# A change to a kernel

A Trainium2 kernel in raw Bass for eight cores. Each change is traced through the code before it is run; then its result is given, and at the end why.

## The inputs

From the reference program:

~~~python
D_MODEL = 1024
BATCH = 8
SEQ = 2048
DEPTH = 4
DEC_BATCH = 128
DEC_SEQ = 1
PAST_LEN = 16384
PAGE_SIZE = 128
CONV_WIDTH = D_MODEL // 2
CONV_HEADS = 8
CONV_K = 3
SSM_WIDTH = D_MODEL // 2
SSM_GROUP = 16
SSM_GROUPS = SSM_WIDTH // SSM_GROUP
SSM_STATE = 64
_FF_RAW = (8 * D_MODEL + 2) // 3
D_FF = ((_FF_RAW + 255) // 256) * 256
N_IN = 3 * CONV_WIDTH + SSM_WIDTH + 2 * D_MODEL
RMS_EPS = 1e-6
DT_MIN = 1e-3
DT_MAX = 1e-1
kernel_name = "gated_conv_s5_hybrid_step"
def setup_inputs(seed: int = 0) -> dict:
    key = jax.random.key(seed)
    ks = jax.random.split(key, 32)
    f32 = jnp.float32
    nrm = lambda k, s, sc: jax.random.normal(k, s, f32) * sc
    lam_im_base = jnp.pi * jnp.arange(SSM_STATE, dtype=f32)
    return {
        "x_prompt": nrm(ks[0], (BATCH, SEQ, D_MODEL), 1.0),
        "x_sample": nrm(ks[1], (DEC_BATCH, DEC_SEQ, D_MODEL), 1.0),
        "state_conv": nrm(ks[2], (DEPTH, DEC_BATCH, CONV_K - 1, CONV_WIDTH), 1.0),
        "state_ssm_re": nrm(ks[3], (DEPTH, DEC_BATCH, SSM_GROUPS, SSM_STATE), 0.5),
        "state_ssm_im": nrm(ks[4], (DEPTH, DEC_BATCH, SSM_GROUPS, SSM_STATE), 0.5),
        "norm1_g": 1.0 + nrm(ks[5], (DEPTH, D_MODEL), 0.02),
        "w_in": nrm(ks[6], (DEPTH, D_MODEL, N_IN), D_MODEL ** -0.5),
        "conv_w": nrm(ks[7], (DEPTH, CONV_K, CONV_WIDTH), CONV_K ** -0.5),
        "conv_b": nrm(ks[8], (DEPTH, CONV_WIDTH), 0.01),
        "ssm_lam_re": -0.5 + nrm(ks[9], (DEPTH, SSM_GROUPS, SSM_STATE), 0.01),
        "ssm_lam_im": lam_im_base + nrm(ks[10], (DEPTH, SSM_GROUPS, SSM_STATE), 0.01),
        "ssm_log_dt": jax.random.uniform(ks[11], (DEPTH, SSM_GROUPS), f32,
                                         math.log(DT_MIN), math.log(DT_MAX)),
        "ssm_b_re": nrm(ks[12], (DEPTH, SSM_GROUPS, SSM_STATE, SSM_GROUP), (2 * SSM_GROUP) ** -0.5),
        "ssm_b_im": nrm(ks[13], (DEPTH, SSM_GROUPS, SSM_STATE, SSM_GROUP), (2 * SSM_GROUP) ** -0.5),
        "ssm_c_re": nrm(ks[14], (DEPTH, SSM_GROUPS, SSM_GROUP, SSM_STATE), SSM_STATE ** -0.5),
        "ssm_c_im": nrm(ks[15], (DEPTH, SSM_GROUPS, SSM_GROUP, SSM_STATE), SSM_STATE ** -0.5),
        "ssm_d": nrm(ks[16], (DEPTH, SSM_WIDTH), 1.0),
        "w_glu": nrm(ks[17], (DEPTH, SSM_WIDTH, SSM_WIDTH), SSM_WIDTH ** -0.5),
        "b_glu": nrm(ks[18], (DEPTH, SSM_WIDTH), 0.01),
        "w_branch": nrm(ks[19], (DEPTH, CONV_WIDTH + SSM_WIDTH, D_MODEL), (D_MODEL // 2) ** -0.5),
        "w_out": nrm(ks[20], (DEPTH, D_MODEL, D_MODEL), (2 * DEPTH * D_MODEL) ** -0.5),
        "norm2_g": 1.0 + nrm(ks[21], (DEPTH, D_MODEL), 0.02),
        "w_gate_up": nrm(ks[22], (DEPTH, D_MODEL, 2 * D_FF), D_MODEL ** -0.5),
        "w_down": nrm(ks[23], (DEPTH, D_FF, D_MODEL), (2 * DEPTH * D_FF) ** -0.5),
        "final_g": 1.0 + nrm(ks[24], (D_MODEL,), 0.02),
    }
~~~

## The kernel

This version passes the check below. Parts that the changes do not touch are left out, as marked.

~~~python
import math
from contextlib import ExitStack
import numpy as np
import concourse.bass as bass
import concourse.mybir as mybir
from concourse.bass_utils import run_bass_kernel_spmd
F32 = mybir.dt.float32
BF16 = mybir.dt.bfloat16
ALU = mybir.AluOpType
AF = mybir.ActivationFunctionType
D = 1024
DEPTH = 4
NS = 16
# ... lines 14 to 16 left out
NCOL = 1040
# ... lines 18 to 20 left out
PTB = {"n1": 0, "n2": 32, "fg": 64, "cw": 72, "cb": 120, "bg": 136, "d": 152}
# ... lines 22 to 29 left out
def unit_table():
    u = []
    def win(tag, *c):
        u.append((tag, "w_in", 0, 8, list(c)))
    for f0 in range(2):
# ... lines 35 to 42 stand in the diff
    for j in range(8):
        if j % 2 == 0:
            u.append(("wb", "w_branch", 0, 8, [(128 * j, 256)]))
# ... lines 46 to 49 left out
    for (t0, nt) in FFN_PASSES:
# ... lines 51 to 57 left out
ULEN = [kt * sum(n for _, n in cols) for (_, _, _, kt, cols) in UNITS]
UOFF = [sum(ULEN[:i]) for i in range(NU)]
WLEN = sum(ULEN)
# ... lines 61 to 67 stand in the diff
    def mark(self, kind, *key, by=1):
        self.n[kind] = self.n.get(kind, 0) + by
        self.at[(kind,) + key] = self.n[kind]
        return self.sems[kind], by
# ... lines 72 to 74 left out
    def wait_ge(self, kind, *key):
        if self.counting:
            return
        v = self.counts.at[(kind,) + key]
        if self.seen.get(kind, 0) < v:
            self.seen[kind] = v
            self.eng.wait_ge(self.counts.sems[kind], v)
class Counting:
    def then_inc(self, sem, by):
        return self
    def wait_ge(self, sem, v):
        return self
# ... lines 87 to 92 left out
    def tensor_scalar(self, *a, **k):
        return self
# ... lines 95 to 98 left out
    def tensor_copy(self, *a, **k):
        return self
# ... lines 101 to 108 left out
    def dma_start(self, *a, **k):
        return self
def build():
    nc = bass.Bass("TRN2", target_bir_lowering=False, dynamic_dma_scratch_size=4096)
    def din(name, shape):
        return nc.dram_tensor(name, list(shape), F32, kind="ExternalInput").ap()
    def dout(name, shape):
        return nc.dram_tensor(name, list(shape), F32, kind="ExternalOutput").ap()
# ... lines 117 to 124 left out
    bch_in = din("bch", [DEPTH, 4, 32, 512])
# ... lines 126 to 132 left out
    chd = nc.dram_tensor("chd", [5, DEPTH, 4, 2, 2, 4, 64], F32, kind="Internal").ap()
    es = ExitStack()
    def sb(name, shape, dt=F32):
        return es.enter_context(nc.sbuf_tensor(name, list(shape), dt))
    X = sb("X", [128, 8, NCOL])
    H = sb("H", [128, 8, NCOL], BF16)
# ... lines 139 to 148 stand in the diff
    CAF = sb("CAF", [128, 2, 16, 9, 32], BF16)
    KF = sb("KF", [128, 16, 256], BF16)
    BXB = sb("BXB", [128, 2, 16, 32], BF16)
    PRS = sb("PRS", [128, 5, 512])
    AB = sb("AB", [128, 7, 64])
# ... lines 154 to 163 left out
    SNEW = sb("SNEW", [128, 2, 16, NS])
    SCV = sb("SCV", [128, 2, 4, NS])
    CINS = sb("CINS", [128, 4, NS])
# ... lines 167 to 175 stand in the diff
    mark = counts.mark
    state = {"counting": True}
    BANK = {}
    SLOT = {}
    UNIT_END = {}
    def bc(ap, dims, off=0):
        return bass.AP(ap.tensor, ap.offset + off, [list(ap.ap[0])] + [list(x) for x in dims])
    def pcol(name, idx):
        r = PTB[name] + idx
        return PT[:, r:r + 1]
# ... lines 186 to 189 left out
    def has_s(it):
        return it // DEPTH == SAMPLE_HALF
# ... lines 192 to 215 left out
    def tensor(e):
        W = Waits(e, counts, state["counting"])
        rel = {}
        st = {"u": 0, "banks": list(range(8)), "i": 0}
# ... lines 220 to 226 left out
        def unit(tag):
            i = st["u"]
            ui = i % NU
            assert UNITS[ui][0] == tag, (tag, UNITS[ui])
            st["u"] = i + 1
            slot = i % NSLOT
            W.wait_ge(f"w{slot}", i)
            kt = UNITS[ui][3]
            return i, RING[:, slot, 0:ULEN[ui]].rearrange("p (k c) -> p k c", k=kt), kt
# ... lines 236 to 244 left out
        def by_row(outs, n_id, b, c0, n, banks, mid=None):
# ... lines 246 to 259 left out
        def sums(n_id, b, c0, n, bk=None):
            bk = ring() if bk is None else take(bk)
            BANK["sum", n_id, b] = bk
            for kt in range(8):
                W.wait_ge("sq", n_id, b, kt)
                ins = e.matmul(PS[:, bk, 0:n], lhsT=ONESB[:], rhs=H[:, kt, c0:c0 + n], start=kt == 0, stop=kt == 7)
            ins.then_inc(*mark("sum", n_id, b))
            rel[bk] = ("rstd", n_id, b, 0)
        def kf_taps(it, r):
            bk = take(7)
            W.wait_ge("caf", it, 7, 1)
            W.wait_ge("bxb", it, 1)
            for i in range(2):
                q = 2 * r + i
                for ri in range(2):
                    for s4 in range(4):
                        ins = e.matmul(PS[32 * s4:32 * s4 + 32, bk, 256 * i + 32 * s4:256 * i + 256], lhsT=BXB[:, ri, q, :],
                                       rhs=CAF[:, ri, q, 0:8 - s4, :], start=i == 0 and ri == 0, stop=ri == 1,
                                       tile_position=(0, 32 * s4), skip_group_check=True)
            ins.then_inc(*mark("kfp", it, r))
            rel[bk] = ("kfd", it, r)
        H8 = [(k, k) for k in range(8)]
        def state_in(it, f):
# ... lines 283 to 297 left out
        def state_out(it, f):
            hb = f % 2
# ... lines 300 to 319 left out
        def sample_in(it):
            b = ring()
            BANK[it, "sb"] = b
            W.wait_ge("vs", it, 3)
            for q in range(16):
                for ri in range(2):
# ... lines 326 to 332 stand in the diff
                e.matmul(PS[:, 2, NS * q:NS * q + NS], lhsT=KF[:, q, 0:128], rhs=VS[:, q, :], start=q == 0, stop=False, skip_group_check=True)
            W.wait_ge("sstb", it)
            for q in range(16):
# ... lines 336 to 340 left out
        def conv_in(it, w, f, b, c0, n):
            W.wait_ge("h", 2 * it, b, 7)
            proj(w, 0, H, H8, c0, n, ("cin", it, f, b), it, "c", f, b)
            proj(w, 1, H, H8, c0, n, ("vcp", it, f, b), it, "v", f, b)
# ... lines 345 to 357 left out
        def mixer(it, first_sums):
            blks = blocks(it)
            nb = len(blks)
            wz = [unit("zu"), unit("zu")]
            wc = unit("cv")
            st["banks"] = [0, 1, 2, 3]
            for b, (c0, n) in enumerate(blks):
                by_row([(wz[f // 2], f % 2, (it, "u", f, b), ("ut", it, f, b)) for f in range(4)], 2 * it, b, c0, n, (4, 5, 6, 7),
                       first_sums if b == 0 else None)
                conv_in(it, wc, 0, b, c0, n)
# ... lines 368 to 387 stand in the diff
            wg = None
            for i, (j, b) in enumerate(ahead):
                if b == 0:
# ... lines 391 to 432 left out
        def ffn(it):
            blks = blocks(it)
            nb = len(blks)
            n_id = 2 * it + 1
# ... lines 437 to 440 left out
            for pi, (t0, nt) in enumerate(FFN_PASSES):
                k0 = 0
                if pi == 0:
                    ws = [unit("fgu"), unit("fgu")]
                    w2 = unit("fgu")
                    for b, (c0, n) in enumerate(blks):
# ... lines 447 to 454 stand in the diff
                    w = unit("fgu")
                    for b, (c0, n) in enumerate(blks):
                        gu(w, t, b, c0, n)
# ... lines 458 to 479 left out
        for b, (c0, n) in enumerate(blocks(0)):
# ... lines 481 to 483 left out
        for it in range(NIT):
            blks = blocks(it)
            nb = len(blks)
# ... lines 487 to 498 left out
    def scalar(e):
        W = Waits(e, counts, state["counting"])
        rel = {}
        def act(out, in_, func, **kw):
            return e.activation(out=out, in_=in_, func=func, **kw)
# ... lines 504 to 509 left out
        def norm(it, which, n_id, b, c0, n):
# ... lines 511 to 517 left out
            for kt in range(8):
# ... lines 519 to 525 left out
                act(H[:, kt, c0:c0 + n], X[:, kt, c0:c0 + n], AF.Square).then_inc(*mark("sq", n_id, b, kt))
            i = slot(b, ("fgx", it, b, 7) if which == "fg" else ("h", n_id, b, 7), "rstd", n_id, b)
            W.wait_ge("sum", n_id, b)
# ... lines 529 to 558 stand in the diff
            for s4 in range(3):
                h = slice(32 * s4, 32 * s4 + 32)
                act(KF[h, 2 * r:2 * r + 2, 32 * s4 + 32:128], PS[h, 7, :].rearrange("p (q c) -> p q c", q=2)[:, :, 32 * s4 + 32:128],
                    AF.Copy).then_inc(*mark("kfa", it, r, s4))
        def mixer(it):
            half, l = half_of(it)
            blks = blocks(it)
            nb = len(blks)
# ... lines 567 to 569 left out
            def v_copy(f, b, c0, n):
                i = slot(b, ("cin", it, f, b), it, "v", f, b)
                W.wait_ge("proj", it, "v", f, b)
                act(SCR[:, i, 0:n], PS[:, BANK[it, "v", f, b], 0:n], AF.Copy).then_inc(*mark("vcp", it, f, b))
            def taps_begin(f):
                i = 4 + 2 * (f % 2)
                slot(i, ("ya", it, f, nb - 1), it, "acc", f)
                slot(i + 1, ("ya", it, f, nb - 1), it, "acc+", f)
                acc = bass.AP(SCR[:].tensor, SCR[:, i, :].offset, [list(SCR[:].ap[0]), [1, NCOL]])
# ... lines 579 to 585 stand in the diff
                    W.wait_ge("ssm", it, f, "y", rg // 2)
                    for s4 in range(4):
                        src = PS[32 * s4:32 * s4 + 32, 2 + rg // 2, 256 * (rg % 2):256 * (rg % 2) + 256].rearrange("p (h k) -> p h k", h=2)
                        dst = bc(R[32 * rg:32 * rg + 32, YS + f, 128 * s4:128 * s4 + 1], [[512, 2], [1, 128]])
                        act(dst, src, AF.Gelu).then_inc(*mark("ys", it, f, rg, s4))
# ... lines 591 to 598 stand in the diff
                    act(at, PS[:, BANK[it, name, j, b], 0:n], AF.Sigmoid).then_inc(*mark("gate", it, j, b, g))
            for b, (c0, n) in enumerate(blks):
                for f in range(4):
# ... lines 602 to 619 stand in the diff
                if i == nb - 1:
                    gelu(2)
                    if has_s(it):
                        W.wait_ge("ssm", it, "sy")
# ... lines 624 to 637 left out
        def ffn(it):
            blks = blocks(it)
            nb = len(blks)
            st = {"k": 0, "step": 0}
            g = tables(it + 1) if it + 1 < NIT else None
            nxt = next(g) if g is not None else None
            def step():
# ... lines 645 to 649 left out
            def silu(t, b, c0, n):
                i = slot(st["k"] % 5 + 3, ("g", it, t, b), it, "silu", t, b)
                st["k"] += 1
                W.wait_ge("proj", it, "g", t, b)
                act(SCR[:, i, 0:n], PS[:, BANK[it, "g", t, b], 0:n], AF.Silu).then_inc(*mark("silu", it, t, b))
            for pi, (t0, nt) in enumerate(FFN_PASSES):
# ... lines 656 to 663 stand in the diff
                        silu(t, b, c0, n)
                        step()
# ... lines 666 to 687 left out
        for b, (c0, n) in enumerate(blocks(0)):
            norm(0, "n1", 0, b, c0, n)
        for it in range(NIT):
# ... lines 691 to 702 left out
    STEP = {}
    def vector(e):
        W = Waits(e, counts, state["counting"])
        st = {"v": 0}
        def tt(out, a, b, op):
            return e.tensor_tensor(out=out, in0=a, in1=b, op=op)
        def stt(out, a, s, b, op0, op1):
            return e.scalar_tensor_tensor(out=out, in0=a, scalar=s, in1=b, op0=op0, op1=op1)
        def own():
            st["v"] += 1
            return mark("v", st["v"])
        def done():
            W.wait_ge("v", st["v"])
        def norm(it, which, n_id, b, c0, n, kts=range(8)):
            half, l = half_of(it)
            i = SLOT["rstd", n_id, b]
            W.wait_ge("rstd", n_id, b, 1)
            name = {"n1": ("n1", l * 8), "n2": ("n2", l * 8), "fg": ("fg", 0)}[which]
            for kt in kts:
                xb = x_before(it, which, kt, b)
                if xb is not None:
                    W.wait_ge(*xb)
                dst = X if which == "fg" else H
                m = mark("fgx", it, b, kt) if which == "fg" else mark("h", n_id, b, kt)
                stt(dst[:, kt, c0:c0 + n], X[:, kt, c0:c0 + n], pcol(name[0], name[1] + kt), SCR[:, i, 0:n], ALU.mult, ALU.mult).then_inc(*m)
        def add_x(it, what, j, b, c0, n):
            W.wait_ge("proj", it, what, j, b)
            prev = {"wo": ("x", it - 1, "fd1", j, b), "fd0": ("x", it, "wo", j, b), "fd1": ("x", it, "fd0", j, b)}[what]
            if what == "wo" and it % DEPTH == 0:
                x_loaded(W, it // DEPTH, b, c0, n, j)
# ... lines 733 to 749 stand in the diff
            yield
            e.tensor_copy(TW[:, 1, :, 0:1], AB[:, 5, q0:q0 + 16].rearrange("p (q o) -> p q o", o=1)).then_inc(*own())
# ... lines 752 to 754 left out
            while n_ < 128:
# ... lines 756 to 774 left out
                tt(TW[:, 1, :, n_:2 * n_], z1, z2, ALU.add).then_inc(*(own() if n_ < 64 else mark("tw", it)))
                done()
# ... lines 777 to 847 stand in the diff
            for s4 in range(4):
                h = slice(32 * s4, 32 * s4 + 32)
                m = mark("kfd", it, r) if s4 == 3 else own()
                tt(KF[h, 2 * r:2 * r + 2, 32 * s4:32 * s4 + 32], PS[h, 7, :].rearrange("p (q c) -> p q c", q=2)[:, :, 32 * s4:32 * s4 + 32],
                   PRS[h, 3, :].rearrange("p (q c) -> p q c", q=16)[:, 2 * r:2 * r + 2, :], ALU.add).then_inc(*m)
        def mixer(it):
            half, l = half_of(it)
            blks = blocks(it)
# ... lines 856 to 898 stand in the diff
                W.wait_ge("tap", it, f)
                for b, (c0, n) in enumerate(blks):
                    W.wait_ge("proj", it, "zb", f, b)
                    tt(R[:, YA + f, c0:c0 + n], acc[:, c0:c0 + n], PS[:, BANK[it, "zb", f, b], 0:n], ALU.mult).then_inc(*mark("ya", it, f, b))
            def scan(f):
                hb = f % 2
# ... lines 905 to 923 left out
            def scan_rest(f):
                hb = f % 2
# ... lines 926 to 949 left out
                tt(HC[:, l, 0, qs], o1(v1[:, 0]), o1(v2[:, 0]), ALU.subtract).then_inc(*own())
                tt(HC[:, l, 1, qs], o1(v1[:, 1]), o1(v2[:, 1]), ALU.add).then_inc(*mark("scan", it, f, "end"))
            def sample_ssm():
                ar = bc(AB[:, 0, 16 * l:16 * l + 16], [[1, 16], [0, NS]])
                ai = bc(AB[:, 1, 16 * l:16 * l + 16], [[1, 16], [0, NS]])
                t1 = PRS[:, 0, 0:256].rearrange("p (q t) -> p q t", t=NS)
# ... lines 956 to 973 stand in the diff
                    W.wait_ge("ssm", it - 1, 3, "y", 1)
                for c in range(c0 // 128, min(c0 + n, 1024) // 128):
                    hs, s4 = c // 4, c % 4
                    for rg in range(4):
                        e.tensor_copy(V[32 * s4:32 * s4 + 32].rearrange("p (f r) h k -> p r f h k", f=4)[:, rg, :, hs],
                                      R[32 * rg:32 * rg + 32, UT:UT + 4, 128 * c:128 * c + 128]).then_inc(*mark("vu", it, c, rg))
                if c0 + n > 1024:
                    for rg in range(4):
                        e.tensor_copy(VS[96:128].rearrange("p (f r) t -> p r f t", f=4)[:, rg],
                                      R[32 * rg:32 * rg + 32, UT:UT + 4, 1024:1024 + NS]).then_inc(*mark("vs", it, rg))
            def merge(j, b, c0, n):
# ... lines 985 to 991 left out
                tt(R[:, MT[j], c0:c0 + n], ga, gs, ALU.add).then_inc(*mark("m", it, j, b))
            if it:
                W.wait_ge("tap", it - 1, 3)
            for b, (c0, n) in enumerate(blks):
# ... lines 996 to 1016 stand in the diff
            for b, (c0, n) in enumerate(blks):
                for mo in range(4):
# ... lines 1019 to 1026 left out
        def tail(it, what, which, n_it, n_id):
            blks = blocks(it)
            nb = len(blks)
            for b, (c0, n) in enumerate(blks):
# ... lines 1031 to 1035 left out
                else:
                    pc0, pn = blks[b - 1]
                    norm(n_it, which, n_id, b - 1, pc0, pn, range(0, 2))
                    add_x(it, what, TAILJ[2], b, c0, n)
# ... lines 1040 to 1046 stand in the diff
            st["step"] = 0
            g = tables(it + 1) if it + 1 < NIT else None
            def step():
# ... lines 1050 to 1053 left out
            def glu(t, t0, b, c0, n):
                i = SLOT[it, "silu", t, b]
                W.wait_ge("silu", it, t, b)
                W.wait_ge("proj", it, "up", t, b)
                tt(R[:, t - t0, c0:c0 + n], SCR[:, i, 0:n], PS[:, BANK[it, "up", t, b], 0:n], ALU.mult).then_inc(*mark("g", it, t, b))
            for pi, (t0, nt) in enumerate(FFN_PASSES):
# ... lines 1060 to 1067 stand in the diff
                        glu(t, t0, b, c0, n)
                        step()
                if pi == 1 and g is not None:
# ... lines 1071 to 1079 left out
        def parameters():
# ... lines 1081 to 1147 left out
            e.tensor_copy(TP[:, 0:8, :], PS[0:64, 5:7, :].rearrange("p b (z c) -> p (b z) c", z=4)).then_inc(*own())
            e.tensor_copy(TP[:, 8:10, :], PS[0:64, 7, 0:256].rearrange("p (z c) -> p z c", z=2)).then_inc(*mark("pv", "tp"))
        W.wait_ge("msk")
# ... lines 1151 to 1159 stand in the diff
            for j in range(4):
                if j % 2 == 0:
                    for b, (c0, n) in enumerate(blks):
# ... lines 1163 to 1174 left out
        W = Waits(e, counts, state["counting"])
# ... lines 1176 to 1196 left out
    def sync(e):
        W = Waits(e, counts, state["counting"])
# ... lines 1199 to 1204 left out
        def prep_loads(it):
            l = it % DEPTH
            stb = GS[:, 0].rearrange("p q (z x) -> p (q z) x", z=2).rearrange("p (z q) x -> p z (q x)", z=2)
            stc = GS[:, 1].rearrange("p q (z x) -> p (q z) x", z=2).rearrange("p (z q) x -> p z (q x)", z=2)
            if it:
# ... lines 1210 to 1230 stand in the diff
            l = it % DEPTH
            if l:
                W.wait_ge("snew", it - 1)
                W.wait_ge("sstb", it - 1)
                W.wait_ge("tap", it - 1, 3)
# ... lines 1236 to 1248 left out
        for b, (c0, n) in enumerate(blocks(0)):
            load_x(0, b, c0, n)
        W.wait_ge("pv", "tp")
        for z in range(10):
            m, ri = z // 2, z % 2
# ... lines 1254 to 1257 left out
        for it in range(NIT):
# ... lines 1259 to 1288 left out
    for _ in range(2):
# ... lines 1290 to 1303 left out
def kernel(**inp):
# ... lines 1305 to 1320 left out
    pt = f(np.concatenate([rows(inp["norm1_g"], 32), rows(inp["norm2_g"], 32), rows(inp["final_g"], 8), rows(inp["conv_w"], 48),
# ... lines 1322 to 1324 left out
    lam = f(np.stack([state(inp["ssm_lam_re"]), state(inp["ssm_lam_im"]), ldt], 0).transpose(3, 4, 0, 1, 2).reshape(128, 3, 64))
    bb = np.stack([f(inp["ssm_b_re"]), f(inp["ssm_b_im"])], 1).reshape(DEPTH, 2, 4, 4, 2, 64, 16)
    bst = f(bb.transpose(0, 4, 5, 1, 2, 3, 6).reshape(DEPTH, 128, 2, 256))
    bch = f(bb.transpose(0, 2, 4, 6, 1, 3, 5).reshape(DEPTH, 4, 32, 512))
    cc = np.stack([f(inp["ssm_c_re"]), f(inp["ssm_c_im"])], 1).reshape(DEPTH, 2, 16, 2, 16, 64)
    cst = f(cc.transpose(0, 3, 5, 1, 2, 4).reshape(DEPTH, 128, 2, 256))
# ... lines 1331 to 1359 left out
~~~

## The check

Each version is built for the chip and then run in the instruction-level simulator with its race detector on. The run must end, and the outputs must be finite and agree with the reference within bounds. A version can fail by a data race, a semaphore race, a deadlock, NaN or inf, wrong values, a read of memory that it has not written, or a refusal by the build. The simulator fills memory that was never written with NaN and refuses most reads of bytes that still belong to an earlier tile.

## Change 1, to the kernel above

~~~diff
--- before.py
+++ after.py
@@ -35,8 +35,8 @@
         win("zu", (1536 + 256 * f0, 256))
     for f in range(4):
         win("cv", (512 + 128 * f, 128), (1024 + 128 * f, 128))
-        if f % 2 == 0:
-            win("zb", (128 * f, 256))
+        if f % 2:
+            win("zb", (128 * f - 128, 256))
     for j in range(3):
         win("gg", (2048 + 128 * j, 128), (3072 + 128 * j, 128))
     u.append(("glu", "w_glu", 0, 4, [(0, 512)]))
@@ -61,7 +61,7 @@
 KINDS = ("proj", "ssm", "sum", "kfp", "par",
          "ut", "vcp", "acc", "ys", "gate", "sig", "silu", "sq", "rstd", "wbf", "bxb", "caf", "kfa", "sstb", "pex",
          "v", "cin", "tap", "ya", "h", "x", "utg", "m", "g", "hbf", "scan", "tw", "cm", "kfd", "fgx", "snew", "pv",
-         "msk", "vu", "vs", "dd")
+         "msk", "vu", "vs", "dd", "snc")
 class Counts:
     def __init__(self, sems):
         self.sems, self.at, self.n = sems, {}, {}
@@ -139,10 +139,11 @@
     R = sb("R", [128, 16, NCOL], BF16)
     RING = sb("RING", [128, NSLOT, 2048], BF16)
     SCR = sb("SCR", [128, NSCR, 520])
-    CIN = sb("CIN", [128, 256 + NCOL])
+    CIN0 = sb("CIN", [128, 256 + NCOL])
     TW = sb("TW", [128, 2, 16, 128])
     GS = sb("GS", [128, 2, 4, 128])
-    HBF = sb("HBF", [128, 2, 2, 4, 129], BF16)
+    HB2 = sb("HBF", [128, 2, 1032], BF16)
+    HBF = HB2[:].rearrange("p h (r q k) -> p h r q k", r=2, q=4)
     V = sb("V", [128, 16, 2, 128], BF16)
     VS = sb("VS", [128, 16, NS], BF16)
     WBF = sb("WBF", [128, 2, 2, 16, 128], BF16)
@@ -167,9 +168,16 @@
     PS = es.enter_context(nc.psum_tensor("ps", [128, 8, 512], F32))
     CH = R[:, 0:2, :].rearrange("p a b -> p (a b)").bitcast(F32)[:, 0:640].rearrange("p (z c) -> p z c", z=10)
     TP = R[0:64, 12:16, :].rearrange("p a b -> p (a b)").bitcast(F32)[:, 0:1280].rearrange("p (z c) -> p z c", z=10)
+    CIN1 = R[:, 12:16, :].rearrange("p a b -> p (a b)").bitcast(F32)[:, 0:256 + NCOL]
+    CINB = (CIN0[:], CIN1)
+    VF = V[:].rearrange("p q h k -> p (q h k)").bitcast(F32).rearrange("p (f x) -> p f x", f=4)
+    HF = [HB2[:, hb, :].bitcast(F32)[:, 0:512] for hb in range(2)]
+    PW = (CIN0[:, 0:512], CIN0[:, 512:1024], PRS[:, 1, :], PRS[:, 2, :])
+    PA = (HF[0], HF[1], PRS[:, 0, :], HF[0])
     dma_kinds = ([f"w{i}" for i in range(NSLOT)] + [f"lx{b}{k}" for b in range(3) for k in range(2)]
-                 + ["lxs", "lam", "pt", "bst", "cst", "pbt", "pw", "pa4", "sst", "scv",
-                    "chd", "yst", "ystb", "scs0", "scs1", "ssn", "out"])
+                 + ["lxs", "lam", "pt", "bst", "cst", "sst", "scv",
+                    "chd", "yst", "ystb", "scs0", "scs1", "ssn", "out"]
+                 + [f"{k}{f}" for k in ("pbt", "pw", "pa4") for f in range(4)])
     sems = {k: es.enter_context(nc.semaphore(f"s_{k}")) for k in KINDS}
     sems.update({k: es.enter_context(nc.semaphore(f"d_{k}")) for k in dma_kinds})
     counts = Counts(sems)
@@ -326,7 +334,7 @@
                     ins = e.matmul(PS[:, b, 256 * ri + NS * q:256 * ri + NS * q + NS], lhsT=WBF[:, 1, ri, q, :], rhs=VS[:, q, :],
                                    start=q == 0 and ri == 0, stop=True, skip_group_check=True)
             ins.then_inc(*mark("ssm", it, "sb"))
-            rel[b] = ("snew", it)
+            rel[b] = ("snc", it)
         def sample_out(it):
             take(2)
             for q in range(16):
@@ -368,20 +376,27 @@
             st["banks"] = [4, 5, 6, 7]
             wb_ = None
             for f in range(4):
+                if f < 3:
+                    wc = unit("cv")
+                    for b, (c0, n) in enumerate(blks):
+                        conv_in(it, wc, f + 1, b, c0, n)
+                if it:
+                    state_in(it, f)
                 if f % 2 == 0:
                     wb_ = unit("zb")
                 for b, (c0, n) in enumerate(blks):
                     proj(wb_, f % 2, H, H8, c0, n, ("ya", it, f, b), it, "zb", f, b)
-                if f < 3:
-                    wc = unit("cv")
-                    for b, (c0, n) in enumerate(blks):
-                        conv_in(it, wc, f + 1, b, c0, n)
-                if it == 0 and f == 0:
-                    for r in range(8):
-                        kf_taps(0, r)
-                state_in(it, f)
-                if f == 1 or f == 2:
+                if it and (f == 1 or f == 2):
                     state_out(it, f - 1)
+            if it == 0:
+                for r in range(8):
+                    kf_taps(0, r)
+                state_in(0, 0)
+                state_in(0, 1)
+                state_out(0, 0)
+                state_in(0, 2)
+                state_out(0, 1)
+                state_in(0, 3)
             if has_s(it):
                 sample_in(it)
             ahead = [(j, b) for j in range(3) for b in range(nb)][:6 if nb == 2 else 7]
@@ -447,8 +462,9 @@
                         outs = []
                         for t in range(2):
                             outs += [(ws[t], 0, (it, "g", t, b), ("silu", it, t, b)), (ws[t], 1, (it, "up", t, b), ("g", it, t, b))]
-                        by_row(outs, n_id, b, c0, n, [0, 1, 2, 3] if b % 2 == 0 else [4, 5, 6, 0],
-                               (lambda: sums(n_id, nb - 1, *blks[nb - 1], 6)) if b == 0 else None)
+                        by_row(outs, n_id, b, c0, n, [0, 1, 2, 3] if b % 2 == 0 else [4, 5, 6, 7],
+                               (lambda: sums(n_id, nb - 1, *blks[nb - 1], 7)) if b == 0 else None)
+                    for b, (c0, n) in enumerate(blks):
                         gu(w2, 2, b, c0, n)
                     k0 = 3
                 for t in range(t0 + k0, t0 + nt):
@@ -529,30 +545,39 @@
             act(SCR[:, i, 0:n], PS[:, BANK["sum", n_id, b], 0:n], AF.Ln, bias=EPSC[:, 0:1], scale=1.0 / D).then_inc(*mark("rstd", n_id, b, 0))
             W.wait_ge("rstd", n_id, b, 0)
             act(SCR[:, i, 0:n], SCR[:, i, 0:n], AF.Exp, scale=-0.5).then_inc(*mark("rstd", n_id, b, 1))
-        def tables(it):
-            w = [PRS[:, 1, :].rearrange("p (z x) -> p z x", z=2), PRS[:, 2, :].rearrange("p (z x) -> p z x", z=2)]
-            stc = GS[:, 1].rearrange("p q (z x) -> p (q z) x", z=2).rearrange("p (z q) x -> p z (q x)", z=2)
-            def v4(t):
-                return t.rearrange("p z (q c) -> p z q c", q=16)
+        PQ = [PRS[:, z, :].rearrange("p (z q c) -> p z q c", z=2, q=16) for z in range(5)]
+        STC = GS[:, 1].rearrange("p q (z x) -> p (q z) x", z=2).rearrange("p (z q) x -> p z (q x)", z=2).rearrange("p z (q c) -> p z q c", q=16)
+        def inputs(it):
             for f in range(4):
                 for hs in (1, 0):
                     for g2 in range(2):
                         yield ("cm", it, "w", f, hs)
                         W.wait_ge("cm", it, "w", f, hs)
-                        act(WBF[:, hs, :, 4 * f:4 * f + 4, 64 * g2:64 * g2 + 64], w[1 - hs].rearrange("p z (q x) -> p z q x", q=4), AF.Copy,
+                        src = VF[:, f, :] if hs else PW[f]
+                        act(WBF[:, hs, :, 4 * f:4 * f + 4, 64 * g2:64 * g2 + 64], src.rearrange("p (z q x) -> p z q x", z=2, q=4), AF.Copy,
                             scale=MG2[:, g2:g2 + 1]).then_inc(*mark("wbf", it, f, hs, g2))
+        def outputs_begin(it):
             for g2 in range(2):
                 h = slice(64 * g2, 64 * g2 + 64)
                 yield ("cm", it, "bx")
                 W.wait_ge("cm", it, "bx")
-                act(BXB[h, :, :, 16 * g2:16 * g2 + 16], v4(w[0])[h], AF.Copy).then_inc(*mark("bxb", it, g2))
-            for m in range(9):
-                src = stc if m == 0 else w[m % 2]
+                act(BXB[h, :, :, 16 * g2:16 * g2 + 16], PQ[1][h], AF.Copy).then_inc(*mark("bxb", it, g2))
+            yield from outputs(it, 0, 0)
+        def outputs(it, m0, m1):
+            for m in range(m0, m1 + 1):
+                src = STC if m == 0 else PQ[1 + m % 2]
                 for g2 in range(2):
                     h = slice(64 * g2, 64 * g2 + 64)
                     yield ("cm", it, "c", m)
                     W.wait_ge("cm", it, "c", m)
-                    act(CAF[h, :, :, m, 16 * g2:16 * g2 + 16], v4(src)[h], AF.Copy).then_inc(*mark("caf", it, m, g2))
+                    act(CAF[h, :, :, m, 16 * g2:16 * g2 + 16], src[h], AF.Copy).then_inc(*mark("caf", it, m, g2))
+        def tables(it):
+            yield from inputs(it)
+            yield from outputs_begin(it)
+            yield from outputs(it, 1, 8)
+        def run(g):
+            for _ in g:
+                pass
         def kf_taps(it, r):
             W.wait_ge("kfp", it, r)
             act(KF[:, 2 * r:2 * r + 2, 128:256], PS[:, 7, :].rearrange("p (q c) -> p q c", q=2)[:, :, 128:256], AF.Copy).then_inc(*mark("kfa", it, r, 3))
@@ -579,7 +604,7 @@
                 ncol = 1040 if has_s(it) else 1024
                 for b in range(nb):
                     W.wait_ge("cin", it, f, b)
-                act(acc[:, 0:ncol], CIN[:, 256:256 + ncol], AF.Identity, scale=pcol("cw", l * 12 + 8 + f),
+                act(acc[:, 0:ncol], CINB[f % 2][:, 256:256 + ncol], AF.Identity, scale=pcol("cw", l * 12 + 8 + f),
                     bias=pcol("cb", l * 4 + f)).then_inc(*mark("acc", it, f))
             def gelu(f):
                 for rg in range(4):
@@ -591,8 +616,6 @@
             def gate(j, b, c0, n):
                 if j == 0:
                     W.wait_ge("ssm", it, 3, "b")
-                    if has_s(it):
-                        W.wait_ge("ssm", it, "sb")
                 for (name, (kind, i, at), g) in zip(("ga", "gs"), gate_at(it, j, b, n), range(2)):
                     slot((kind, i) if kind == "wbg" else i, ("m", it, j, b), it, name, j, b)
                     W.wait_ge("proj", it, name, j, b)
@@ -602,18 +625,27 @@
                     W.wait_ge("proj", it, "u", f, b)
                     act(R[:, UT + f, c0:c0 + n], PS[:, BANK[it, "u", f, b], 0:n], AF.Copy).then_inc(*mark("ut", it, f, b))
                 v_copy(0, b, c0, n)
+            if it == 0:
+                run(inputs(0))
             for f in range(4):
                 taps_begin(f)
                 if f < 3:
                     for b, (c0, n) in enumerate(blks):
                         v_copy(f + 1, b, c0, n)
-                if it == 0 and f == 0:
-                    for _ in tables(0):
-                        pass
-                    for r in range(8):
-                        kf_taps(0, r)
-                if f == 1 or f == 2:
+                if it == 0:
+                    run(outputs_begin(0) if f == 0 else outputs(0, 2 * f - 1, 2 * f if f < 3 else 8))
+                elif f == 1 or f == 2:
                     gelu(f - 1)
+            if it == 0:
+                for r in range(8):
+                    kf_taps(0, r)
+                gelu(0)
+                gelu(1)
+            if has_s(it):
+                W.wait_ge("ssm", it, "sb")
+                if l:
+                    W.wait_ge("ssn", it - 1)
+                act(SNEW[:].rearrange("p r q t -> p (r q t)"), PS[:, BANK[it, "sb"], :], AF.Copy).then_inc(*mark("snc", it))
             ahead = [(j, b) for j in range(3) for b in range(nb)][:6 if nb == 2 else 7]
             for i, (j, b) in enumerate(ahead):
                 gate(j, b, *blks[b])
@@ -656,8 +688,10 @@
                 k0 = 0
                 if pi == 0:
                     for b, (c0, n) in enumerate(blks):
-                        for t in range(3):
+                        for t in range(2):
                             silu(t, b, c0, n)
+                    for b, (c0, n) in enumerate(blks):
+                        silu(2, b, c0, n)
                     k0 = 3
                 for t in range(t0 + k0, t0 + nt):
                     for b, (c0, n) in enumerate(blks):
@@ -733,17 +767,10 @@
             else:
                 W.wait_ge(*prev)
             tt(X[:, j, c0:c0 + n], X[:, j, c0:c0 + n], PS[:, BANK[it, what, j, b], 0:n], ALU.add).then_inc(*mark("x", it, what, j, b))
-        def tables(it):
-            l = it % DEPTH
-            q0 = 16 * l
-            ach = PRS[:, 0, :].rearrange("p (z x) -> p z x", z=2)
-            w = [PRS[:, 1, :].rearrange("p (z x) -> p z x", z=2), PRS[:, 2, :].rearrange("p (z x) -> p z x", z=2)]
-            P = PRS[:, 3, :].rearrange("p (z x) -> p z x", z=2)
-            Q = PRS[:, 4, :].rearrange("p (z x) -> p z x", z=2)
-            stb = GS[:, 0].rearrange("p q (z x) -> p (q z) x", z=2).rearrange("p (z q) x -> p z (q x)", z=2)
-            stc = GS[:, 1].rearrange("p q (z x) -> p (q z) x", z=2).rearrange("p (z q) x -> p z (q x)", z=2)
-            def swap(t):
-                return bass.AP(t.tensor, t.offset + 256, [list(t.ap[0]), [-256, 2], [1, 256]])
+        PQ = [PRS[:, z, :].rearrange("p (z x) -> p z x", z=2) for z in range(5)]
+        STB, STC = (GS[:, z].rearrange("p q (z x) -> p (q z) x", z=2).rearrange("p (z q) x -> p z (q x)", z=2) for z in range(2))
+        def turns(it):
+            q0 = 16 * (it % DEPTH)
             if it:
                 W.wait_ge("scan", it - 1, 3, "end")
             e.tensor_copy(TW[:, 0, :, 0:1], AB[:, 4, q0:q0 + 16].rearrange("p (q o) -> p q o", o=1)).then_inc(*own())
@@ -777,71 +804,79 @@
                 if n_ == 64:
                     W.wait_ge("tw", it)
                 n_ *= 2
-            def cmul(out, s, mr, mi, *name):
-                yield
-                tt(P, s, mr, ALU.mult).then_inc(*own())
-                yield
-                tt(Q, swap(s), mi, ALU.mult).then_inc(*own())
-                yield
-                done()
-                tt(out[:, 0, :], P[:, 0, :], Q[:, 0, :], ALU.subtract).then_inc(*own())
-                yield
-                tt(out[:, 1, :], P[:, 1, :], Q[:, 1, :], ALU.add).then_inc(*mark("cm", it, *name))
-                STEP["cm", it, *name] = st["step"]
-                W.wait_ge("cm", it, *name)
             yield
-            wr = bc(w[1], [[0, 2], [1, 256]])
-            wi = bc(w[1], [[0, 2], [1, 256]], 256)
-            ar = bc(ach, [[0, 2], [1, 256]])
-            ai = bc(ach, [[0, 2], [1, 256]], 256)
+        def cmul(it, out, s, mr, mi, *name):
+            P, Q = PQ[3], PQ[4]
+            yield
+            tt(P, s, mr, ALU.mult).then_inc(*own())
+            yield
+            tt(Q, bass.AP(s.tensor, s.offset + 256, [list(s.ap[0]), [-256, 2], [1, 256]]), mi, ALU.mult).then_inc(*own())
+            yield
+            done()
+            tt(out[:, 0, :], P[:, 0, :], Q[:, 0, :], ALU.subtract).then_inc(*own())
+            yield
+            tt(out[:, 1, :], P[:, 1, :], Q[:, 1, :], ALU.add).then_inc(*mark("cm", it, *name))
+            STEP["cm", it, *name] = st["step"]
+            W.wait_ge("cm", it, *name)
+        def inputs(it):
             for f in range(4):
-                for k in ("pbt", "pw", "pa4"):
-                    W.wait_ge(k, it, f)
-                yield from cmul(w[0], w[0], wr, wi, "w", f, 1)
-                yield from cmul(w[1], w[0], ar, ai, "w", f, 0)
+                pb, pw = (t.rearrange("p (z x) -> p z x", z=2) for t in (VF[:, f, :], PW[f]))
+                W.wait_ge(f"pbt{f}", it)
+                W.wait_ge(f"pw{f}", it)
+                yield from cmul(it, pb, pb, bc(PW[f], [[0, 2], [1, 256]]), bc(PW[f], [[0, 2], [1, 256]], 256), "w", f, 1)
+                W.wait_ge(f"pa4{f}", it)
+                yield from cmul(it, pw, pb, bc(PA[f], [[0, 2], [1, 256]]), bc(PA[f], [[0, 2], [1, 256]], 256), "w", f, 0)
+        def v4(t):
+            return t.rearrange("p z (q c) -> p z q c", q=16)
+        def cmul_s(it, out, s, zr, zi, conj, *name):
+            P, Q = PQ[3], PQ[4]
+            q0 = 16 * (it % DEPTH)
             def cmr(z):
                 return bc(AB[:, z, q0:q0 + 16], [[0, 2], [1, 16], [0, 16]])
-            def v4(t):
-                return t.rearrange("p z (q c) -> p z q c", q=16)
-            def cmul_s(out, s, zr, zi, conj, *name):
-                yield
-                tt(v4(P), v4(s), cmr(zr), ALU.mult).then_inc(*own())
-                yield
-                sw = bass.AP(s.tensor, s.offset + 256, [list(s.ap[0]), [-256, 2], [16, 16], [1, 16]])
-                tt(v4(Q), sw, cmr(zi), ALU.mult).then_inc(*own())
-                yield
-                done()
-                tt(out[:, 0, :], P[:, 0, :], Q[:, 0, :], ALU.add if conj else ALU.subtract).then_inc(*own())
-                yield
-                tt(out[:, 1, :], P[:, 1, :], Q[:, 1, :], ALU.subtract if conj else ALU.add).then_inc(*mark("cm", it, *name))
-                STEP["cm", it, *name] = st["step"]
-                W.wait_ge("cm", it, *name)
+            yield
+            tt(v4(P), v4(s), cmr(zr), ALU.mult).then_inc(*own())
+            yield
+            sw = bass.AP(s.tensor, s.offset + 256, [list(s.ap[0]), [-256, 2], [16, 16], [1, 16]])
+            tt(v4(Q), sw, cmr(zi), ALU.mult).then_inc(*own())
+            yield
+            done()
+            tt(out[:, 0, :], P[:, 0, :], Q[:, 0, :], ALU.add if conj else ALU.subtract).then_inc(*own())
+            yield
+            tt(out[:, 1, :], P[:, 1, :], Q[:, 1, :], ALU.subtract if conj else ALU.add).then_inc(*mark("cm", it, *name))
+            STEP["cm", it, *name] = st["step"]
+            W.wait_ge("cm", it, *name)
+        def outputs_begin(it):
             W.wait_ge("bst", it)
-            W.wait_ge("wbf", it, 3, 1, 1)
-            yield from cmul_s(w[0], stb, 2, 3, False, "bx")
+            W.wait_ge("wbf", it, 2, 0, 1)
+            yield from cmul_s(it, PQ[1], STB, 2, 3, False, "bx")
             yield
             W.wait_ge("cst", it)
-            e.tensor_scalar(out=stc[:, 1, :], in0=stc[:, 1, :], scalar1=-1.0, scalar2=None, op0=ALU.mult, op1=ALU.bypass).then_inc(*mark("cm", it, "c", 0))
+            e.tensor_scalar(out=STC[:, 1, :], in0=STC[:, 1, :], scalar1=-1.0, scalar2=None, op0=ALU.mult, op1=ALU.bypass).then_inc(*mark("cm", it, "c", 0))
             STEP["cm", it, "c", 0] = st["step"]
             W.wait_ge("cm", it, "c", 0)
-            s = stc
             W.wait_ge("wbf", it, 3, 0, 1)
-            for m in range(8):
-                if m == 0:
-                    o = w[1]
-                else:
-                    if m == 1:
-                        W.wait_ge("bxb", it, 1)
-                    else:
-                        W.wait_ge("caf", it, m - 1, 1)
-                    o = w[0] if s is w[1] else w[1]
-                yield from cmul_s(o, s, 0, 1, True, "c", m + 1)
-                s = o
+        def outputs(it, m0, m1):
+            for m in range(m0, m1 + 1):
+                if m == 2:
+                    W.wait_ge("bxb", it, 1)
+                if m > 2:
+                    W.wait_ge("caf", it, m - 2, 1)
+                yield from cmul_s(it, PQ[1 + m % 2], STC if m == 1 else PQ[1 + (m - 1) % 2], 0, 1, True, "c", m)
+        def skips(it):
             yield
             done()
-            r0 = PTB["d"] + q0
+            r0 = PTB["d"] + 16 * (it % DEPTH)
             tt(PRS[:, 3, :].rearrange("p (q c) -> p q c", q=16), bc(ID32[:, 0:1], [[0, 16], [1, 32]]), bc(PT[:, r0:r0 + 1], [[1, 16], [0, 32]]),
                ALU.mult).then_inc(*mark("dd", it))
+        def tables(it):
+            yield from turns(it)
+            yield from inputs(it)
+            yield from outputs_begin(it)
+            yield from outputs(it, 1, 8)
+            yield from skips(it)
+        def run(g):
+            for _ in g:
+                pass
         def kf_skip(it, r):
             W.wait_ge("dd", it)
             W.wait_ge("kfa", it, r, 2)
@@ -856,43 +891,40 @@
             nb = len(blks)
             sample = has_s(it)
             def cin(f):
-                if f:
-                    W.wait_ge("tap", it, f - 1)
-                elif it:
-                    W.wait_ge("tap", it - 1, 3)
                 for b, (c0, n) in enumerate(blks):
                     cin1(f, b, c0, n)
             def cin1(f, b, c0, n):
                 W.wait_ge("proj", it, "c", f, b)
                 W.wait_ge("vcp", it, f, b)
-                if f:
-                    W.wait_ge("acc", it, f - 1)
-                elif it:
-                    W.wait_ge("acc", it - 1, 3)
-                tt(CIN[:, 256 + c0:256 + c0 + n], PS[:, BANK[it, "c", f, b], 0:n], SCR[:, SLOT[it, "v", f, b], 0:n], ALU.mult).then_inc(*mark("cin", it, f, b))
+                if f > 1 or it:
+                    before = (it, f - 2) if f > 1 else (it - 1, f + 2)
+                    W.wait_ge("acc", *before)
+                    W.wait_ge("tap", *before)
+                tt(CINB[f % 2][:, 256 + c0:256 + c0 + n], PS[:, BANK[it, "c", f, b], 0:n], SCR[:, SLOT[it, "v", f, b], 0:n], ALU.mult).then_inc(*mark("cin", it, f, b))
             def taps(f):
+                CB = CINB[f % 2]
                 w0, w1 = pcol("cw", l * 12 + f), pcol("cw", l * 12 + 4 + f)
                 acc = bass.AP(SCR[:].tensor, SCR[:, SLOT[it, "acc", f], :].offset, [list(SCR[:].ap[0]), [1, NCOL]])
                 def row(a):
-                    return CIN[:, 128 * a:128 * a + 256].rearrange("p (r k) -> p r k", r=2)
+                    return CB[:, 128 * a:128 * a + 256].rearrange("p (r k) -> p r k", r=2)
                 W.wait_ge("cin", it, f, nb - 1)
                 e.tensor_copy(row(0)[:, :, 1:128], row(8)[:, :, 0:127]).then_inc(*own())
                 e.tensor_copy(row(0)[:, :, 0:1], CONVST[:, l, :, f:f + 1]).then_inc(*own())
                 done()
                 e.tensor_copy(CONVST[:, l, :, f:f + 1], row(8)[:, :, 127:128]).then_inc(*own())
                 W.wait_ge("acc", it, f)
-                stt(acc[:, 0:1024], CIN[:, 128:1152], w1, acc[:, 0:1024], ALU.mult, ALU.add).then_inc(*own())
+                stt(acc[:, 0:1024], CB[:, 128:1152], w1, acc[:, 0:1024], ALU.mult, ALU.add).then_inc(*own())
                 done()
                 if sample:
                     sa = acc[:, 1024:1040]
                     if f == 0 and it % DEPTH:
                         W.wait_ge("scs1", it - 1)
-                    e.tensor_copy(CINS[:, f, :], CIN[:, 1280:1296]).then_inc(*mark("tap", it, f, "s"))
+                    e.tensor_copy(CINS[:, f, :], CB[:, 1280:1296]).then_inc(*mark("tap", it, f, "s"))
                     W.wait_ge("scv", l)
                     stt(sa, SCV[:, 1, f, :], w1, sa, ALU.mult, ALU.add).then_inc(*own())
                     done()
                     stt(sa, SCV[:, 0, f, :], w0, sa, ALU.mult, ALU.add).then_inc(*own())
-                stt(acc[:, 0:1024], CIN[:, 0:1024], w0, acc[:, 0:1024], ALU.mult, ALU.add).then_inc(*mark("tap", it, f))
+                stt(acc[:, 0:1024], CB[:, 0:1024], w0, acc[:, 0:1024], ALU.mult, ALU.add).then_inc(*mark("tap", it, f))
             def ya(f):
                 acc = bass.AP(SCR[:].tensor, SCR[:, SLOT[it, "acc", f], :].offset, [list(SCR[:].ap[0]), [1, NCOL]])
                 done()
@@ -956,18 +988,16 @@
                 t2 = PRS[:, 0, 256:512].rearrange("p (q t) -> p q t", t=NS)
                 W.wait_ge("sst", l)
                 W.wait_ge("scan", it, 3, "end")
-                if l:
-                    W.wait_ge("ssn", it - 1)
+                W.wait_ge("snc", it)
                 for ri in range(2):
                     tt(t1, SST[:, ri], ar, ALU.mult).then_inc(*own())
                     tt(t2, SST[:, 1 - ri], ai, ALU.mult).then_inc(*own())
                     done()
-                    tt(SNEW[:, ri], t1, t2, ALU.subtract if ri == 0 else ALU.add).then_inc(*own())
+                    tt(SNEW[:, ri], SNEW[:, ri], t1, ALU.add).then_inc(*own())
                     done()
-                W.wait_ge("ssm", it, "sb")
-                for ri in range(2):
-                    tt(SNEW[:, ri], SNEW[:, ri], PS[:, BANK[it, "sb"], 256 * ri:256 * ri + 256].rearrange("p (q t) -> p q t", t=NS),
-                       ALU.add).then_inc(*(mark("snew", it) if ri else own()))
+                    tt(SNEW[:, ri], SNEW[:, ri], t2, ALU.subtract if ri == 0 else ALU.add).then_inc(*(mark("snew", it) if ri else own()))
+                    if ri == 0:
+                        done()
             def spread(b, c0, n):
                 W.wait_ge("ut", it, 3, b)
                 if it and b == 0:
@@ -996,21 +1026,26 @@
                 spread(b, c0, n)
                 cin1(0, b, c0, n)
             taps(0)
-            ya(0)
             cin(1)
             if it == 0:
-                st["step"] = 0
-                for _ in tables(0):
-                    pass
+                for f in range(4):
+                    ya(f)
+                    run(outputs_begin(0) if f == 0 else outputs(0, 2 * f - 1, 2 * f if f < 3 else 8))
+                    if f < 3:
+                        taps(f + 1)
+                    if f < 2:
+                        cin(f + 2)
+                run(skips(0))
                 for r in range(8):
                     kf_skip(0, r)
             for f in range(4):
                 scan(f)
-                if f < 3:
-                    taps(f + 1)
-                    ya(f + 1)
+                if it:
+                    ya(f)
+                    if f < 3:
+                        taps(f + 1)
                 scan_rest(f)
-                if f < 2:
+                if it and f < 2:
                     cin(f + 2)
             if sample:
                 sample_ssm()
@@ -1040,7 +1075,8 @@
                     norm(n_it, which, n_id, b - 1, pc0, pn, range(2, 4))
                     add_x(it, what, TAILJ[3], b, c0, n)
                     norm(n_it, which, n_id, b - 1, pc0, pn, range(4, 8))
-            norm(n_it, which, n_id, nb - 1, *blks[nb - 1])
+            if which != "n2":
+                norm(n_it, which, n_id, nb - 1, *blks[nb - 1])
         def ffn(it):
             blks = blocks(it)
             nb = len(blks)
@@ -1060,8 +1096,12 @@
                 k0 = 0
                 if pi == 0:
                     for b, (c0, n) in enumerate(blks):
-                        for t in range(3):
+                        if b == nb - 2:
+                            norm(it, "n2", 2 * it + 1, nb - 1, *blks[nb - 1])
+                        for t in range(2):
                             glu(t, t0, b, c0, n)
+                    for b, (c0, n) in enumerate(blks):
+                        glu(2, t0, b, c0, n)
                     k0 = 3
                 for t in range(t0 + k0, t0 + nt):
                     for b, (c0, n) in enumerate(blks):
@@ -1151,9 +1191,12 @@
         e.tensor_reduce(out=MG2[:], in_=IDF[:].rearrange("p (r g c) -> p g r c", r=4, g=2), axis=mybir.AxisListType.XY, op=ALU.add).then_inc(*own())
         e.tensor_reduce(out=ID32[:], in_=IDF[:].rearrange("p (r c) -> p c r", r=4), axis=mybir.AxisListType.X, op=ALU.add).then_inc(*own())
         parameters()
+        st["step"] = 0
+        run(turns(0))
         W.wait_ge("pt")
         for b, (c0, n) in enumerate(blocks(0)):
             norm(0, "n1", 0, b, c0, n)
+        run(inputs(0))
         for it in range(NIT):
             blks = blocks(it)
             mixer(it)
@@ -1210,21 +1253,22 @@
                 W.wait_ge("scan", it - 1, 3, "end")
             e.dma_start(out=stb, in_=bst_in[l]).then_inc(*mark("bst", it, by=16))
             e.dma_start(out=stc, in_=c_in[l]).then_inc(*mark("cst", it, by=16))
-            W.wait_ge("tw", it)
-            if it == 0:
+            if it:
+                W.wait_ge("ssm", it - 1, 3, "y", 1)
+                W.wait_ge("tap", it - 1, 3)
+            else:
                 W.wait_ge("chd", 0)
             for f in range(4):
-                if f:
-                    W.wait_ge("wbf", it, f - 1, 1, 1)
-                    W.wait_ge("cm", it, "w", f - 1, 0)
-                e.dma_start(out=PRS[:, 1, :], in_=bc4(bch_in, l * 65536 + f * 16384, [[0, 4], [512, 32], [1, 512]])).then_inc(*mark("pbt", it, f, by=16))
+                if f == 2:
+                    W.wait_ge("tw", it)
                 o = l * 4096 + f * 1024
+                e.dma_start(out=VF[:, f, :], in_=bc4(bch_in, l * 65536 + f * 16384, [[0, 4], [512, 32], [1, 512]])).then_inc(*mark(f"pbt{f}", it, by=16))
                 for s4 in range(4):
-                    e.dma_start(out=PRS[32 * s4:32 * s4 + 32, 0, :], in_=bc4(chd, 4 * 16384 + o, [[512, 2], [0, 16], [1, 512]])).then_inc(*mark("pa4", it, f, by=16))
-                if f:
-                    W.wait_ge("wbf", it, f - 1, 0, 1)
+                    e.dma_start(out=PW[f][32 * s4:32 * s4 + 32], in_=bc4(chd, (3 - s4) * 16384 + o, [[512, 2], [0, 16], [1, 512]])).then_inc(*mark(f"pw{f}", it, by=16))
+                if f == 3:
+                    W.wait_ge("cm", it, "w", 0, 0)
                 for s4 in range(4):
-                    e.dma_start(out=PRS[32 * s4:32 * s4 + 32, 2, :], in_=bc4(chd, (3 - s4) * 16384 + o, [[512, 2], [0, 16], [1, 512]])).then_inc(*mark("pw", it, f, by=16))
+                    e.dma_start(out=PA[f][32 * s4:32 * s4 + 32], in_=bc4(chd, 4 * 16384 + o, [[512, 2], [0, 16], [1, 512]])).then_inc(*mark(f"pa4{f}", it, by=16))
         def bc4(t, off, dims):
             return bass.AP(t.tensor, t.offset + off, [list(x) for x in dims])
         def sample_in(it):
~~~

### Trace

1. Hunks in order.
 - `unit_table`: the "zb" unit moves behind odd-f "cv" units.
 - `KINDS` gains "snc".
 - Buffers: `CIN0`; `HB2` with view `HBF`; `CIN1` over R rows 12 to 15; `VF` over `V`; `PW` over `CIN0` and `PRS`; `PA` over `HB2` and `PRS`. The "pbt", "pw" and "pa4" semaphores split by f.
 - Tensor: "sb" bank released by "snc"; the it=0 mixer order is new; FFN `by_row` uses bank 7, and `w2` gets its own loop.
 - Scalar: `tables` split into `inputs`, `outputs_begin` and `outputs`; at it=0 `run(inputs(0))` follows the ut/v_copy loop; a copy to `SNEW` is added.
 - Vector: `tables` split; `cin`, `taps`, `sample_ssm`, mixer order, the last "n2" norm moved, and `inputs(0)` run before the mixer.
 - Sync: `prep_loads` loads into `VF`, `PW` and `PA`.

2. Unit order. The table now gives cv0, cv1, zb(0,256), cv2, cv3, zb(256,256). The tensor mixer takes cv0, then for f=0 cv1 and zb, for f=1 cv2, for f=2 cv3 and zb, for f=3 nothing. They agree, and `128 * f - 128` gives 0 and 256. The assert in `unit` holds here.

3. Sizes of the views. `HBF` had 2·4·129 = 1032 bf16 per half; `HB2` has 1032, and `HF` takes 512 fp32 = 1024 bf16. `V` has 16·2·128 = 4096 bf16 = 2048 fp32 = 4·512, so `VF[:, f, :]` is 512 wide. `CIN1` needs 1296 fp32 = 2592 bf16 out of 4160. `PW[1]` ends at 1024 of 1296. All fit. Semaphores rise by 1 + 9 = 10; `KINDS` holds 42 names and the printed DMA names are 26 plus 6 plus `NSLOT`. The Trainium skill's overview gives 256 on the core, of which some are reserved; `NSLOT` is not printed.

4. Does it=0 deadlock at the start? Vector runs `turns(0)`, the norms, then `inputs(0)`. Sync waits "chd" 0, loads f=0 and f=1, waits "tw" 0 (marked in `turns(0)`), loads f=2, and for f=3 waits `("cm", it, "w", 0, 0)`, which vector marks after the f=0 loads alone. No wait in vector `inputs` names a scalar increment. It therefore finishes without scalar, and no cycle shows.

5. The it=0 mixer. Scalar goes ut, v_copy(0), `run(inputs(0))`, taps_begin(0), v_copy(1), `outputs_begin(0)`. Vector goes spread, cin1(0), taps(0), cin(1), ya(0), `outputs_begin(0)`. taps(0) needs acc 0, which follows scalar's inputs; ya(0) needs zb 0, issued behind the c/v projections that cin(1) and v_copy(1) release. Those come earlier on both engines. The order can proceed.

6. Who still reads `VF` when the vector engine leaves `inputs(0)`? Scalar `inputs` reads `src = VF[:, f, :] if hs else PW[f]` after `W.wait_ge("cm", it, "w", f, hs)`. At it=0 these sixteen activations are issued only after every ut and v_copy(0) of all blocks. The old vector loop was tied to them by the sync waits on "wbf" f-1 before each reload; those waits are removed. They were needed then because `PRS[:, 1]` was reused; now the storage is `V`, whose next writer is `spread`.

7. `spread` for it=0, b=0, c0=0. Its waits are `W.wait_ge("ut", it, 3, b)` and, under `if it and b == 0`, the "ssm" wait, which it=0 skips. Then `e.tensor_copy(V[32 * s4:32 * s4 + 32]...[:, rg, :, hs], ...)` writes c = 0 to 3, hs=0, on all four partition quadrants and all q. In fp32 terms `VF` f=0 covers q 0 to 3, so these writes hit the first half of every q of every f. The mixer reaches it directly: `if it: W.wait_ge("tap", it - 1, 3)` is skipped, and the loop calls `spread(b, c0, n)`.

8. Could the "ut" wait order the reads? Ut (f=3, b=0) is incremented before v_copy(0, 0) and before any "wbf" activation on scalar's queue. Reaching it says nothing about activations that come later. The vector engine's last earlier waits are on "cm" (its own) and the DMA loads; pa4 of f=3 waits on "cm" only. No printed line makes vector wait on "wbf" before `outputs_begin`, where `W.wait_ge("wbf", it, 2, 0, 1)` stands, well after spread. In the other direction, scalar's "wbf" reads wait on "cm" only, not on "vu". The skill's architecture overview says engines run in parallel and only semaphores order them. Spread's writes and the `VF` reads are therefore unordered: a real race.

9. Does the same happen on `CIN0`? `cin1(0, b, ...)` waits "proj" and `("vcp", it, 0, b)`; with f=0 and it=0 the "acc"/"tap" branch is skipped. It writes `CIN0[:, 256 + c0 ...]`, columns 256 onward, inside `PW[0]` and `PW[1]`, which scalar reads for hs=0 with f=0 and f=1 after all v_copy(0). Nothing orders these either. taps(0) does wait on acc 0, behind those reads, but cin1(0) comes earlier.

10. Is it>0 safe? `tables(it)` is interleaved in `ffn(it - 1)`; vector's `outputs_begin` waits wbf (2,0,1) and then (3,0,1), the last scalar read of `VF` and `PW`, before mixer(it) spreads. Sync waits "ssm" it-1 y 1 and "tap" it-1 3 before loading over V, `CIN0` and `HB2`. That closes later iterations; only it=0 is exposed.

11. `SNEW`: scalar waits "ssm" "sb" and, if l, "ssn" it-1, then copies a 512-wide bank and marks "snc"; `sample_ssm` waits "snc" before adding, with `done()` between dependent steps. The signs for t1 and t2 match the old form. Bank release on "snc" follows the only reader. No fault there.

12. `CIN1` over R: its first write at it=0 is cin(1), after `inputs(0)`. That waited for DMAs issued behind "chd", so the TP reads are done. Other users of R rows 12 to 15 depend on unprinted row constants and are left open.

13. Weighing: steps 7 and 9 give conflicting accesses in the first mixer on every schedule, with no semaphore path either way. In time, the spread copies probably also overwrite inputs before scalar reads them, so values would spoil too, but the detector meets the unordered accesses first. The forecast is a data race at it=0 on `V`/`VF`, then on `CIN0`/`PW`.

Verdict before the run: it fails with a data race (chance of passing: 4 in 100).

### Result

The version failed with a data race.

~~~text
RaceCondition: Single-core race (core 0)
WRITE(V) without proper synchronization with prior op READ(V) which is Activation instruction #39, but this WRITE is only synchronized with Activation instructions through #31.
Prior Instruction I-25353 : ACT Activation out=[dt.bfloat16@WBF_set+4160:[[8192, 128], [2048, 2], [128, 4], [1, 64]]] in=[dt.float32@V_set:[[2048, 128], [1, 512]], 0, dt.float32@MG2_set+1:[[2, 128], [1, 1]], 0] func=ActivationFunctionType.Copy  update:S[s_wbf]++1
Current Instruction I-30592 : DVE TensorCopy out=[dt.bfloat16@V_set:[[4096, 32], [1024, 4], [1, 128]]] in=[dt.bfloat16@R_set+8320:[[16640, 32], [1040, 4], [1, 128]]]  update:S[s_vu]++1
~~~

## Trying a fix

Steps 7 and 8 found this: `spread` writes `V` (I-30592) while the `inputs(0)` activation I-25353 may still read `VF`. The write is ordered only through Activation #31, the read is #39. Running `inputs(0)` before the "ut" and "vcp" marks also mends step 9's `CIN0`.

~~~diff
--- before.py
+++ after.py
@@ -621,4 +621,6 @@
                     W.wait_ge("proj", it, name, j, b)
                     act(at, PS[:, BANK[it, name, j, b], 0:n], AF.Sigmoid).then_inc(*mark("gate", it, j, b, g))
+            if it == 0:
+                run(inputs(0))
             for b, (c0, n) in enumerate(blks):
                 for f in range(4):
@@ -626,6 +628,4 @@
                     act(R[:, UT + f, c0:c0 + n], PS[:, BANK[it, "u", f, b], 0:n], AF.Copy).then_inc(*mark("ut", it, f, b))
                 v_copy(0, b, c0, n)
-            if it == 0:
-                run(inputs(0))
             for f in range(4):
                 taps_begin(f)
~~~

The existing waits on "ut" in `spread` and on "vcp" in `cin1` now follow all sixteen `VF` and `PW` reads on the scalar queue. The vector engine finishes `inputs(0)` without a scalar mixer increment, so no cycle shows, and a wait before `spread` could have blocked bank release. No count or space changes. The risk left is a second fault hidden so far, for instance in `CIN1` over R rows 12 to 15, whose users other than TP depend on unprinted row constants. Chance of passing: 77 in 100.

The patched version passed the check.

The run confirms the order: "ut" and "vcp" now follow every `inputs(0)` read, so the patch cures the race for `V` and `CIN0`, and nothing that it hid failed, `CIN1` included. It was not run on a chip. The scalar engine's ut and `v_copy(0)` copies at it=0 no longer overlap the vector engine's `inputs(0)`. That an added wait "could have blocked bank release" was a guess resting on the left-out `blocks`.

## Why change 1 failed

The deciding rule, from the Trainium skill's architecture overview, is that engines run in parallel and order only through semaphores. ScalarE's queue is strict FIFO and each increment is attached to its activation, so a count covers the reads issued before it and none issued after. On a chip the values could spoil too, since a spread copy could replace inputs not yet read. Before the change these inputs stood in `PRS`, whose reloads waited on "wbf".

The trace in hindsight. Step 8 decided it: "ut" (3,0) precedes every "wbf" activation there, and nothing else ordered the vector engine.

Step 7's "c = 0 to 3" rests on the left-out `blocks`. Step 10 relies on an unprinted part of `ffn`, and step 12 left R's row constants open.

Step 13's "probably also overwrite" is a guess: the message lists the read as the prior op, and later values were not run.

Step 9's second fault, `cin1(0, ...)` over `PW[0]` and `PW[1]`, was not reported. In the patched version their hs=0 reads precede every "vcp" increment, on which `cin1` waits. Step 9's remark that taps(0) waits on acc 0 is too kind: its first two copies, into `row(0)`, write columns 0 to 255 of `CIN0`, inside `PW[0]`, before `W.wait_ge("acc", it, f)`. They were unordered with the `PW[0]` reads as well. They follow `cin1(0, ...)` on the vector engine, so the patched version covers them too.

To carry over. When a change places temporary inputs in a buffer that another phase fills, check the first iteration separately: the next writer must be ordered after the last read, here by a wait on an activation's count that comes after it, since an earlier count from that engine's queue does not cover later reads.
